# A change to a kernel

A Trainium2 kernel in Tile. Each change is traced through the code before it is run; then its result is given, and at the end why.

## The inputs

From the reference program:

~~~python
D_MODEL = 1024
BATCH = 1
SEQ = 1024
DEPTH = 2
GRID_W = 64
CTX_LEN = 256
N_MIXERS = 2
HEAD_DIM = 64
N_HEADS = D_MODEL // HEAD_DIM
A_KV_HEADS = 4
A_GROUPS = N_HEADS // A_KV_HEADS
A_WINDOW = 128
A_BLOCK = 128
A_INNER = N_HEADS * HEAD_DIM
A_KV_DIM = A_KV_HEADS * HEAD_DIM
A_IN_DIM = 2 * A_INNER + 2 * A_KV_DIM
B_KH_MAX = 8
B_KW = 16
B_QW = 16
B_REG_W = 2 * B_KW
B_INNER = N_HEADS * HEAD_DIM
B_IN_DIM = 4 * B_INNER
ROPE_BASE = 10000.0
LN_EPS = 1e-5
NEG_INF = -1e30
DEEPNORM_ALPHA = (2.0 * DEPTH) ** 0.25
DEEPNORM_BETA = (8.0 * DEPTH) ** -0.25
N_LAYERS_A = (DEPTH + 1) // 2
N_LAYERS_B = DEPTH // 2
kernel_name = "hybrid_window_gqa_neighbourhood_diffusion_trunk"
_drawn_inputs = setup_inputs
def setup_inputs(seed: int = 0) -> dict:
    key = jax.random.key(seed)
    ks = jax.random.split(key, 14)
    f32 = jnp.float32
    d = D_MODEL
    return {
        "x": jax.random.normal(ks[0], (BATCH, SEQ, d), f32),
        "c": jax.random.normal(ks[1], (BATCH, d), f32),
        "ctx": jax.random.normal(ks[2], (BATCH, CTX_LEN, d), f32),
        "c_ctx": jax.random.normal(ks[3], (d,), f32),
        "w_ada": jax.random.normal(ks[4], (DEPTH, d, 3 * d), f32) * d ** -0.5,
        "b_ada": 0.01 * jax.random.normal(ks[5], (DEPTH, 3 * d), f32),
        "ln_g": 1.0 + 0.05 * jax.random.normal(ks[6], (DEPTH, d), f32),
        "ln_b": 0.02 * jax.random.normal(ks[7], (DEPTH, d), f32),
        "a_w_in": jax.random.normal(ks[8], (N_LAYERS_A, d, A_IN_DIM), f32) * d ** -0.5,
        "a_w_out": jax.random.normal(ks[9], (N_LAYERS_A, A_INNER, d), f32) * (A_INNER ** -0.5 * DEEPNORM_BETA),
        "a_sink": 0.5 * jax.random.normal(ks[10], (N_LAYERS_A, N_HEADS), f32),
        "b_w_in": jax.random.normal(ks[11], (N_LAYERS_B, d, B_IN_DIM), f32) * d ** -0.5,
        "b_w_out": jax.random.normal(ks[12], (N_LAYERS_B, B_INNER, d), f32) * (B_INNER ** -0.5 * DEEPNORM_BETA),
        "b_rel_bias": 0.5 * jax.random.normal(ks[13], (N_LAYERS_B, N_HEADS, 2 * B_KH_MAX - 1, 2 * B_KW - 1), f32),
    }
def setup_inputs(seed=0):
    import zlib
    import numpy as np
    out = dict(_drawn_inputs(seed))
    spreads = {}
    factors = {'b_ada': 8.0, 'a_sink': 34.269, 'b_rel_bias': 4.999, 'ctx': 2.826}
    for name, (base, spread) in spreads.items():
        noise = np.random.default_rng([zlib.crc32(name.encode()), seed]).standard_normal(out[name].shape)
        drawn = base * np.exp(spread * noise) if base else spread * noise
        out[name] = __import__('jax').numpy.asarray(drawn.astype(out[name].dtype))
    for name, factor in factors.items():
        out[name] = (out[name] * factor).astype(out[name].dtype)
    return out
~~~

## The kernel

This version passes the check below. Parts that the changes do not touch are left out, as marked.

~~~python
import math
from contextlib import ExitStack, nullcontext
import ml_dtypes
import numpy as np
import concourse.bass as bass
import concourse.tile as tile
from concourse import bacc, mybir
from concourse.bass_utils import run_bass_kernel_spmd
F32 = mybir.dt.float32
F32R = mybir.dt.float32r
BF16 = mybir.dt.bfloat16
AF = mybir.ActivationFunctionType
ALU = mybir.AluOpType
PSUM = bass.MemoryType.PSUM
DRAM = bass.MemoryType.DRAM
P = 128
D = 1024
S = 1024
C = 256
T = S + C
NH = 16
KT = D // P
ALPHA = math.sqrt(2.0)
EPS = 1e-5
NEG = -1e30
SWAP = [(j + 16) % 32 for j in range(32)]
CHUNKS = ((0, 512), (512, 512), (1024, 256))
AHEAD_A, LIFT_A = 3, 80
AHEAD_B, LIFT_B = 3, 40
BARE_B = 108
GATED_LAST = 1 << 20
SEG = (7, 7, 7, 7, 7, 7, 6, 0)
def f32(ap):
    return ap.bitcast(F32)
class Split:
    def __init__(self, hi, lo):
        self.hi, self.lo = hi, lo
class Tokens:
    def __init__(self, pool, name):
        self.t = [
            [pool.tile([P, KT, n], F32R, tag=f"{x}{c}", bufs=1, name=f"{name}{x}{c}") for c, (_, n) in enumerate(CHUNKS)]
            for x in "hl"
        ]
    def at(self, kt, tok):
        c = min(tok.start // 512, 2)
        return [t[c][:, kt, tok.start - c * 512 : tok.stop - c * 512] for t in self.t]
class OutWeights:
    def __init__(self, pool, name):
        self.pool, self.name, self.t = pool, name, {}
    def half(self, nh):
        self.t[nh] = [self.pool.tile([P, KT, 512], F32R, tag=f"{x}{nh}", bufs=1, name=f"{self.name}{x}{nh}") for x in "hl"]
    def at(self, kt, sl):
        nh, c = sl.start // 512, sl.start // 512 * 512
        return [t[:, kt, sl.start - c : sl.stop - c] for t in self.t[nh]]
def build(tc, i, out):
    nc = tc.nc
    mm = nc.tensor.matmul
    dma = nc.sync.dma_start
    es = ExitStack()
    def pool(name, side="left", **kw):
        st = ExitStack()
        p = st.enter_context(tc.tile_pool(name=name, bufs=1, side=side, reuse_waits="tile", **kw))
        return p, st
    dr = es.enter_context(tc.tile_pool(name="dr", bufs=1, space=DRAM))
    ps = es.enter_context(tc.tile_pool(name="ps", bufs=1, space=PSUM))
    def psbig(name):
        return ps.tile([P, 1024], F32, tag="big", bufs=2, name=name)
    def psone(name):
        return ps.tile([P, 512], F32, tag="one", bufs=4, name=name)
    cp = es.enter_context(tc.tile_pool(name="cp", bufs=1, side="left"))
    cr, cr_st = pool("cr", "right")
    ident = cp.tile([P, P], F32, name="ident")
    cT = cp.tile([P, KT, 2], F32, name="cT")
    nc.scalar.dma_start(cT, i["cT"])
    bad = cp.tile([P, 64], F32, name="bad")[:, 0:52]
    sel = bad[:, 48:52]
    lnc = cp.tile([P, 2, KT], F32, name="lnc")
    half = cr.tile([P, 1], F32, name="half")
    nc.vector.memset(half, -0.5)
    dcol = cp.tile([P, 32, 2], F32, name="dcol")
    colA = cp.tile([P, 2, KT], F32, name="colA")
    colB = cp.tile([P, 2, KT], F32, name="colB")
    kdA = dr.tile([2, 256, T], F32, name="kdA")
    vdA = dr.tile([T, 4, P], F32, name="vdA")
    ogd = dr.tile([8, P, T], F32, name="ogdA")
    ogs = dr.tile([7, 2, P, S], F32, name="ogdB")
    zdd = dr.tile([S, D], F32, name="zdd")
    qdB = [dr.tile([2, P, S], F32, name=f"qdB{p}") for p in range(8)]
    kdB = [dr.tile([2, P, T], F32, name=f"kdB{p}") for p in range(8)]
    vdB = [dr.tile([T, 4, P], F32, name=f"vdB{q}") for q in range(4)]
    wp, wp_st = pool("wp", "left")
    def lift(n):
        return tc.high_priority(n) if n else nullcontext()
    def raw_tile(name):
        return wp.tile([P, 512], F32, tag="wraw", bufs=2, name=name)
    class Weights:
        def __init__(self, srcs):
            self.srcs = srcs
            self.raw, self.got = {}, {}
            self.nl = self.ns = 0
            self.cap = NA
        def load(self, upto):
            while self.nl < min(upto, self.cap):
                j = self.nl
                self.raw[j] = pp.tile([P, 512], F32, tag="wraw", bufs=4, name=f"wr{j}") if j < 8 else raw_tile(f"wr{j}")
                dma(self.raw[j], self.srcs[j])
                self.nl += 1
        def split(self, upto):
            while self.ns < min(upto, self.cap):
# ... lines 110 to 112 left out
                if j in VALUES:
                    t = pp.tile([P, 2, 512], F32R, tag="wada", bufs=10, name=f"wv{j}")
                    hi, lo = t[:, 0], t[:, 1]
                else:
                    hi = wp.tile([P, 512], F32R, tag="whi", bufs=4, name=f"wh{j}")
                    lo = wp.tile([P, 512], F32R, tag="wlo", bufs=4, name=f"wl{j}")
                nc.scalar.copy(hi, r)
                e = nc.vector if 0 < j < 8 or j >= NA and j % 2 else nc.gpsimd
                if j == 1:
                    self.second = lambda lo=lo, r=r, hi=hi: nc.vector.tensor_tensor(lo, r, f32(hi), ALU.subtract)
                else:
                    e.tensor_tensor(lo, r, f32(hi), ALU.subtract)
                self.got[j] = (hi, lo)
                self.ns += 1
    srcs, pos = [], {}
    def add_w(key, aps):
        pos[key] = len(srcs)
        srcs.extend(aps)
    KEYS, VALUES = (0, 1, 4, 5), (2, 3, 6, 7)
    for h in range(2):
        srcs.extend([i["wAk"][nt, h] for nt in range(2)] + [i["wAv"][2 * h + q] for q in range(2)])
    for p in range(8):
        add_w(("Aq", p), [i["wAq"][p, h] for h in range(2)])
        add_w(("Ag", p), [i["wAg"][p, h] for h in range(2)])
    NA = len(srcs)
    for p in range(8):
        add_w(("Bk", p), [i["wBk"][p, h] for h in range(2)])
        add_w(("Bq", p), [i["wBq"][p, h] for h in range(2)])
        if p % 2 == 0:
            add_w(("Bv", p // 2), [i["wBv"][p // 2, q] for q in range(4)])
        add_w(("Bg", p), [i["wBg"][p, h] for h in range(2)])
    w = Weights(srcs)
    def proj_pieces(j0, u, chunks, evac):
        pieces = []
        state = {}
        def piece(ci, t0, n, kq):
            def run():
                if ci == 0 and kq == 0:
                    w.split(j0 + 2)
                    w.split(j0 + 4)
                    w.load(j0 + 6)
                if kq == 0:
                    state["ps"] = psone(f"pj{j0}_{ci}")
                pt = state["ps"]
                for kt in (kq,):
                    hi, lo = w.got[j0 + kt // 4]
                    sl = slice((kt % 4) * P, (kt % 4 + 1) * P)
                    rh, rl = u.at(kt, slice(t0, t0 + n))
                    mm(pt[:, :n], hi[:, sl], rh, start=kt == 0, stop=False)
                    mm(pt[:, :n], hi[:, sl], rl, start=False, stop=False)
                    mm(pt[:, :n], lo[:, sl], rh, start=False, stop=kt == KT - 1)
                if kq == 7:
                    evac(pt, t0, n)
            return (3 * 0.425 * n, run)
        for ci, (t0, n) in enumerate(chunks):
            for kq in range(8):
                pieces.append(piece(ci, t0, n, kq))
        return pieces
    def vproj_pieces(j0, u, evac, b0=0):
        pieces = []
        state = {}
        def piece(b, t, kq):
            def run():
# ... lines 176 to 181 left out
                if t == 0 and kq == 0:
                    state[b] = psone(f"pv{j0}_{b}")
                pt = state[b][:, t * 256 : (t + 1) * 256]
                tok = slice((2 * b + t) * P, (2 * b + t + 1) * P)
                for kt in (2 * kq, 2 * kq + 1):
                    hi, lo = w.got[j0 + kt // 2 if j0 >= 0 else VALUES[kt // 2]]
                    sl = slice((kt % 2) * 256, (kt % 2 + 1) * 256)
                    lh, ll = u.at(kt, tok)
                    mm(pt, lh, hi[:, sl], start=kt == 0 and t == 0, stop=False)
                    mm(pt, lh, lo[:, sl], start=False, stop=False)
# ... lines 192 to 194 left out
            return (6 * 109, run)
        for bs in ((0, 1), (2,), (3,), (4,)) if b0 == 0 and j0 == pos["Bv", 0] else [(b,) for b in range(b0, 5)]:
            for kq in range(4):
                pieces += [piece(b, t, kq) for b in bs for t in range(2)]
        return pieces
    def st_tile(pl):
        return pl.tile([P, 2, 512], F32R, tag="st", bufs=2, name="st")
    def v_evac(pl, vd):
        def evac(pt, b):
            st = st_tile(pl)
            for t in range(2):
                v = st[:, t].rearrange("p (h l d) -> p h l d", h=4, l=2)
                src = pt[:, t * 256 : (t + 1) * 256].rearrange("p (h d) -> p h d", h=4)
                nc.scalar.activation(v[:, :, 0, :], src, AF.Copy, scale=0.5)
                nc.vector.scalar_tensor_tensor(v[:, :, 1, :], src, 0.5, f32(v[:, :, 0, :]), ALU.mult, ALU.subtract)
            t0 = 2 * b * P
            dma(vd[t0 : t0 + 2 * P].rearrange("(t p) h e -> p t (h e)", p=P), f32(st))
        return evac
    def g_evac(pl, g):
        def evac(pt, t0, n):
            th = pl.tile([P, 512], F32, tag="ra", bufs=1, name="th")
            nc.scalar.activation(th[:, :n], pt[:, :n], AF.Tanh, scale=0.5)
            nc.vector.scalar_tensor_tensor(
                g[:, t0 : t0 + n], th[:, :n], 1.0, pt[:, :n], ALU.add, ALU.mult
            )
        return evac
    def merge(att, fill, lead=0.0):
        ta = sum(a[0] for a in att) or 1.0
        tf = sum(f[0] for f in fill)
        ia = jf = 0
        ca = cf = 0.0
        while ia < len(att) or jf < len(fill):
            need = att[ia][2] if ia < len(att) and len(att[ia]) > 2 else 0
            if jf < len(fill) and (ia == len(att) or jf < need or cf - lead <= ca * (tf - lead) / ta):
                cf += fill[jf][0]
                fill[jf][1]()
                jf += 1
            else:
                ca += att[ia][0]
                att[ia][1]()
                ia += 1
    class Sub:
        pass
    def sm_first(pl, sc, width, bias, scale, init, name):
        s = Sub()
        s.w = width
        s.t = pl.tile([P, 656], F32, tag="s", bufs=3, name=f"s_{name}")
        st = pl.tile([P, 16], F32, tag="m", bufs=4, name=f"m_{name}")
        s.m, s.sum, s.rs = (st[:, x : x + 1] for x in range(3))
        outp, in1 = s.t[:, :width], bias
        if len(bias.shape) == 3:
            outp = outp.rearrange("p (a b) -> p a b", a=bias.shape[1])
            sc = sc.rearrange("p (a b) -> p a b", a=bias.shape[1])
        nc.vector.tensor_tensor_reduce(
            outp, sc, in1, scale, init if init is not None else 3e38, ALU.add, ALU.min, accum_out=s.m
        )
        n = width
        if init is not None:
            nc.gpsimd.tensor_copy(s.t[:, width : width + 1], init)
            n += 1
        nc.scalar.activation(s.t[:, :n], s.t[:, :n], AF.Exp, bias=s.m, scale=-1.0, accum_out=s.sum)
        return s
    def sm_second(s):
        nc.vector.reciprocal(s.rs, s.sum)
        nc.gpsimd.tensor_scalar(s.t[:, : s.w], s.t[:, : s.w], s.rs, 1.0, ALU.mult, ALU.mult)
    def sm_transpose(s, order, pt, hl, name):
        n = len(order)
        tp = psbig(f"T_{name}")
        for k, src in enumerate(order):
            nc.tensor.transpose(tp[:, k * P : (k + 1) * P], s.t[:, src * P : (src + 1) * P], ident)
        tv = tp[:, : n * P].rearrange("p (k q) -> p k q", k=n)
        a = name[0] == "A"
        with lift(20 if a else 0):
            nc.scalar.copy(pt.hi[:, :n, hl, :], tv)
        with lift(60 if a else 0):
            nc.vector.tensor_tensor(pt.lo[:, :n, hl, :], tv, f32(pt.hi[:, :n, hl, :]), ALU.subtract)
    def pt_tile(pl, name):
        return Split(
            pl.tile([P, 5, 2, P], F32R, tag="pth", bufs=2, name=f"pth_{name}"),
            pl.tile([P, 5, 2, P], F32R, tag="ptl", bufs=2, name=f"ptl_{name}"),
        )
    def wo_load(src, j):
        r = f32(wp.tile([P, 512], F32R, tag="whi" if j % 2 else "wlo", bufs=4, name=f"wor{j}"))
        dma(r, src[j % 8][:, HALVES[j // 8]])
        return r
    def wo_split(wo, r, j, engines):
        kt, sl = j % 8, HALVES[j // 8]
        if kt == 0:
            wo.half(j // 8)
        hi, lo = wo.at(kt, sl)
        nc.scalar.copy(hi, r)
        engines[j % len(engines)].tensor_tensor(lo, r, f32(hi), ALU.subtract)
    def wo_piece(wo, src, j):
        wo_split(wo, wo_load(src, j), j, (nc.gpsimd, nc.vector))
    def gate_rows(dst, src):
        pg = psbig("gate")
        for j in range(KT):
            nc.tensor.transpose(pg[:, j * P : (j + 1) * P], src[:, j : j + 1].to_broadcast([P, P]), ident)
        nc.scalar.copy(dst, pg)
    def og_load(b):
        rs = []
        for k0 in range(0, KT, 4):
            r = raw_tile("ogr").rearrange("p (k t) -> p k t", k=4)
            dma(r, ogd[k0 : k0 + 4, :, b * P : (b + 1) * P].rearrange("k p t -> p k t"))
            rs.append(r)
        return rs
    def ogs_load(b, alloc):
        o = []
        for k0 in range(0, KT - 1, 4):
            n = min(4, KT - 1 - k0)
            t = alloc(k0 // 4, n)
            for x in range(2):
                dma(f32(t[x]), ogs[k0 : k0 + n, x, :, b * P : (b + 1) * P].rearrange("k p t -> p k t"))
            o += [(t[0][:, k], t[1][:, k]) for k in range(n)]
        return o
    def og_home(pl, tag, bufs=1):
        t = pl.tile([P, 2, KT - 1, P], F32R, tag=tag, bufs=bufs, name="og")
        return lambda k, n: [t[:, x, 4 * k : 4 * k + n] for x in range(2)]
    def og_spare(k, n):
        return [
            wp.tile([P, 512], F32R, tag=x, bufs=4, name="og")[:, : n * P].rearrange("p (k t) -> p k t", k=n)
            for x in ("whi", "wlo")
        ]
    def og_split(pl, rs, tag):
        t = pl.tile([P, 2, KT, P], F32R, tag=tag, bufs=1, name="og")
        k0 = 0
        for r in rs:
            ks = slice(k0, k0 + r.shape[1])
            nc.scalar.copy(t[:, 0, ks], r)
            nc.vector.tensor_tensor(t[:, 1, ks], r, f32(t[:, 0, ks]), ALU.subtract)
            k0 = ks.stop
        return [(t[:, 0, k], t[:, 1, k]) for k in range(k0)]
    def og_small(rs):
        o = []
        for r in rs:
            n = r.shape[1]
            h, l = (
                wp.tile([P, 512], F32R, tag=x, bufs=4, name="og")[:, : n * P].rearrange("p (k t) -> p k t", k=n)
                for x in ("whi", "wlo")
            )
            nc.scalar.copy(h, r)
            nc.vector.tensor_tensor(l, r, f32(h), ALU.subtract)
            o += [(h[:, k], l[:, k]) for k in range(n)]
        return o
    HALVES = (slice(0, 512), slice(512, 1024))
    def part_of(y, sl):
        if len(y) == 3 and sl.start == 768:
            return y[2][:, : sl.stop - sl.start]
        nh, c = sl.start // 512, sl.start // 512 * 512
        return y[nh][:, sl.start - c : sl.stop - c]
    def out_part(y, sl, o, w, kts):
        yy = part_of(y, sl)
        for kt in kts:
            h, l = o[kt]
            wh, wl = w.at(kt, sl)
            mm(yy, h, wh, start=kt == 0, stop=False)
            mm(yy, h, wl, start=False, stop=False)
            mm(yy, l, wh, start=False, stop=kt == KT - 1)
    def ln_stats(pl, st):
        mv = pl.tile([P, 2], F32, tag="mv", bufs=2, name="mv")
        rs = pl.tile([P, 2], F32, tag="rsd", bufs=2, name="rsd")
        nc.vector.bn_aggr(mv, st)
        nc.vector.tensor_scalar(rs[:, 0:1], mv[:, 1:2], EPS, None, ALU.add)
        nc.gpsimd.tensor_tensor(rs[:, 1:2], rs[:, 0:1], half, ALU.pow)
        return mv, rs
    up, up_st = pool("uA", "left")
    uA = Tokens(up, "uA")
    ap_, ap_st = pool("apool", "right")
    pp, pp_st = pool("p0", "right")
    th0 = pp.tile([P, KT, 2], F32, name="th0")
    sil = pp.tile([P, KT, 32], F32, name="sil")
    nc.gpsimd.memset(sil, 0.0)
    zero = pp.tile([P, 512], BF16, name="zero")
    nc.vector.memset(zero, 0.0)
    def warm(out, n):
        for _ in range(n):
            mm(out, zero[:, 0:P], zero, start=True, stop=True)
    warm(psone("warm"), 12)
    nc.scalar.activation(th0, cT, AF.Tanh, scale=0.5)
    nc.vector.scalar_tensor_tensor(th0, th0, 1.0, cT, ALU.add, ALU.mult)
    nc.vector.tensor_scalar(sil[:, :, 0:2], th0, 0.5, None, ALU.mult)
    cos = ap_.tile([P, S], F32, name="cos")
    sin = ap_.tile([P, S], F32, name="sin")
    msk = ap_.tile([P, 1152], BF16, name="msk")
    nsk = ap_.tile([P, NH], F32, name="nsk")
    adc = pp.tile([P, KT, 2, 2], F32, name="adc")
    def rope_evac(store, pl, bufs):
        def evac(pt, t0, n):
            if t0 >= S:
                store(pt[:, :n], t0, n)
                return
            a = pl.tile([P, 512], F32, tag="ra", bufs=bufs, name="ra")
            b = pl.tile([P, 512], F32, tag="rb", bufs=bufs, name="rb")
            nc.vector.stream_shuffle(b, pt, SWAP)
            nc.vector.tensor_tensor(a, pt, cos[:, t0 : t0 + n], ALU.mult)
            nc.gpsimd.tensor_tensor(b, b, sin[:, t0 : t0 + n], ALU.mult)
            nc.vector.tensor_tensor(a, a, b, ALU.add)
            store(a, t0, n)
        return evac
    def k_store(nt):
        def store(src, t0, n):
            st = st_tile(pp)
            nc.scalar.copy(st[:, 0, :n], src)
            nc.vector.tensor_tensor(st[:, 1, :n], src, f32(st[:, 0, :n]), ALU.subtract)
            dma(kdA[:, nt * P : (nt + 1) * P, t0 : t0 + n].rearrange("l p t -> p l t"), f32(st[:, :, :n]))
        return store
# ... lines 401 to 404 left out
    def mod_load(kt, upto):
        wada[kt] = [pp.tile([P, 4, 2 * P], F32, tag="wada", bufs=10, name="wada") for _ in range(2)]
        for hf in range(2):
            dma(wada[kt][hf], i["wadaC"][kt, hf])
        if kt == 0:
            dma(bad, i["bada"])
            nc.vector.tensor_scalar(bad[:, 8:16], bad[:, 8:16], 1.0, None, ALU.add)
        w.load(upto)
        raws[kt] = pp.tile([P, T], F32, tag="hraw", bufs=4, name="hraw")
        dma(raws[kt], i["hT"][:, kt, :])
    def mod_rows(kt):
        ws = wada.pop(kt)
        burst = kt > 0
        for n, hf in enumerate((1, 0) if burst else (0, 1)):
            for r in range(2):
                for x in range(2):
                    for kh in range(2):
# ... lines 422 to 425 left out
                        )
                        if kt == 1 or burst and n + r + x + kh:
                            tc.keep_in_program_order(ins)
        rows[kt] = pp.tile([P, P], F32, tag="rows", bufs=2, name="rows")
# ... lines 430 to 432 left out
    def mod(kt):
        pa = kc[:, 768 + 4 * kt : 772 + 4 * kt]
        mm(pa, rows.pop(kt), sel, start=True, stop=True)
        ins = nc.vector.tensor_tensor(
            adc[:, kt],
            pa.rearrange("p (x v) -> p x v", x=2),
            bad[:, kt : kt + 9 : 8].unsqueeze(2).to_broadcast([P, 2, 2]),
            ALU.add,
        )
        if kt == 2:
            tc.keep_in_program_order(ins)
    def u_make(kt):
        r = raws.pop(kt)
        for c, (t0, n) in enumerate(CHUNKS):
            v, tok = c // 2, slice(t0, t0 + n)
            x = r[:, tok]
            sc, sh = adc[:, kt, 1, v : v + 1], adc[:, kt, 0, v : v + 1]
            if c == 0 and kt:
                nc.scalar.activation(x, x, AF.Identity, bias=sh, scale=sc)
            elif c == 2 and not kt:
                nc.gpsimd.tensor_scalar(x, x, sc, sh, ALU.mult, ALU.add)
            else:
                nc.vector.tensor_scalar(x, x, sc, sh, ALU.mult, ALU.add)
            if c == 1 and kt == 0:
                tc.keep_in_program_order(w.second())
            hi, lo = uA.at(kt, tok)
            nc.scalar.copy(hi, x)
            nc.vector.tensor_tensor(lo, x, f32(hi), ALU.subtract)
    def k_mm(kt, which=slice(None), fixed=False):
        ps = []
        for c, (t0, n) in enumerate(CHUNKS):
            for nt in range(2):
                hi, lo = w.got[KEYS[2 * (kt // 4) + nt]]
                sl = slice((kt % 4) * P, (kt % 4 + 1) * P)
                rh, rl = uA.at(kt, slice(t0, t0 + n))
                pt = kps[c, nt] if c < 2 else kc[:, nt * C : nt * C + C]
                ps.append((pt, hi[:, sl], rh, dict(start=kt == 0 and (c < 2 or nt == 0), stop=False)))
                ps.append((pt, lo[:, sl], rh, dict(start=False, stop=False)))
                ps.append((pt, hi[:, sl], rl, dict(start=False, stop=kt == KT - 1 and (c < 2 or nt == 1))))
        for p in ps[which]:
            ins = mm(*p[:3], **p[3])
            if fixed:
                tc.keep_in_program_order(ins)
    def v_mm(kt):
        hi, lo = w.got[VALUES[kt // 2]]
        sl = slice((kt % 2) * 256, (kt % 2 + 1) * 256)
        for t in range(4):
            lh, ll = uA.at(kt, slice(t * P, (t + 1) * P))
            pt = vps[:, t * 256 : (t + 1) * 256]
            mm(pt, lh, hi[:, sl], start=kt == 0 and t % 2 == 0, stop=False)
            mm(pt, lh, lo[:, sl], start=False, stop=False)
            mm(pt, ll, hi[:, sl], start=False, stop=kt == KT - 1 and t % 2 == 1)
# ... lines 485 to 515 left out
    dma(nsk, i["sink"])
    nc.vector.tensor_scalar(nsk, nsk, -1.0, None, ALU.mult)
    dma(msk, i["maskA"])
    dhalf = cp.tile([P, 24, 2], F32, name="dhalf")
    gh, sums = [], []
    def dot_sum():
        if sums:
            t, acc = sums.pop()
            tc.keep_in_program_order(nc.scalar.activation(t, t, AF.Copy, scale=0.5, accum_out=acc))
    def dot_half(h, j):
        def run():
            dot_sum()
            if j == 0:
                gh.clear()
                for v in range(2):
                    t = px.tile([P, 512], F32, tag=f"gh{v}", bufs=1, name="gh")
                    dma(t, bass.AP(i["cr"].tensor, v * D + h * 512, [[0, P], [1, 512]]))
                    th = px.tile([P, 512], F32, tag="gw", bufs=2, name="gth")
                    nc.scalar.activation(th, t, AF.Tanh, scale=0.5)
                    nc.vector.scalar_tensor_tensor(t, th, 1.0, t, ALU.add, ALU.mult)
                    gh.append(t)
            acc = dhalf if h else dcol
            t = px.tile([P, 512], F32, tag="gw", bufs=2, name="gw")
            dma(t, i["wadaT"][j, :, h * 512 : (h + 1) * 512])
            o = ap_.tile([P, 512], F32, tag="ra", bufs=1, name="gj")
            nc.vector.tensor_tensor_reduce(o, t, gh[0], 0.5, 0.0, ALU.mult, ALU.add, accum_out=acc[:, j, 0:1])
            nc.gpsimd.tensor_tensor(t, t, gh[1], ALU.mult)
            sums.append((t, acc[:, j, 1:2]))
        return (0.0, run, 0)
    def dots_end():
        dot_sum()
        for v in range(2):
            d = dcol[:, 0:24, v]
            nc.vector.tensor_tensor(d, d, dhalf[:, 0:24, v], ALU.add)
            nc.vector.tensor_tensor(d, d, bad[:, 16:40], ALU.add)
            shift, scale = dcol[:, 8:16, v], dcol[:, 16:24, v]
            nc.vector.scalar_tensor_tensor(colA[:, v, :], scale, 1.0, lnc[:, 0, :], ALU.add, ALU.mult)
            nc.vector.scalar_tensor_tensor(colB[:, v, :], scale, 1.0, lnc[:, 1, :], ALU.add, ALU.mult)
            nc.vector.tensor_tensor(colB[:, v, :], colB[:, v, :], shift, ALU.add)
    dots = [dot_half(h, j) for h in range(2) for j in range(24)]
    evs = []
    for c, (t0, n) in enumerate(CHUNKS):
        for nt in range(2):
            pt = kps[c, nt] if c < 2 else kc[:, nt * C : nt * C + C]
            evs.append((1.0, lambda nt=nt, pt=pt, t0=t0, n=n: rope_evac(k_store(nt), pp, 2)(pt, t0, n)))
    merge(evs, [])
    for b in range(2):
        v_evac(pp, vdA)(vps[:, b * 512 : (b + 1) * 512], b)
    merge([], vproj_pieces(-1, uA, v_evac(pp, vdA), 2))
    pp_st.close()
    pq, pq_st = pool("attA", "right")
    qA, gA, kA, vA = {}, {}, {}, {}
    def q_store(p):
        def store(src, t0, n):
            if t0 == 0:
                for h in range(2):
                    qA[2 * p + h] = pq.tile([P, T], F32R, tag="qA", bufs=4, name=f"qA{2 * p + h}")
            for h in range(2):
                q = qA[2 * p + h]
                a = slice(h * 64, h * 64 + 64)
                b = slice(64 - h * 64, 128 - h * 64)
                nc.scalar.copy(q[a, t0 : t0 + n], src[a])
                nc.vector.tensor_tensor(q[b, t0 : t0 + n], src[a], f32(q[a, t0 : t0 + n]), ALU.subtract)
        return store
    def qprojA(p):
        return proj_pieces(pos["Aq", p], uA, CHUNKS, rope_evac(q_store(p), ap_, 1))
    def gprojA(p):
        def gev(pt, t0, n):
            if t0 == 0:
                gA[p] = pq.tile([P, T], F32, tag="gA", bufs=2, name=f"gA{p}")
            g_evac(ap_, gA[p])(pt, t0, n)
        return proj_pieces(pos["Ag", p], uA, CHUNKS, gev)
    def k_load(kv, l):
        k = pq.tile([P, T], F32R, tag="kA", bufs=3, name=f"kA{kv}_{l}")
        for x in range(2):
            dma(f32(k[x * 64 : x * 64 + 64]), kdA[l, kv * 64 : kv * 64 + 64, :])
        kA[kv, l] = k
    def v_loadA(kv):
        v = pq.tile([P, 10, P], F32R, tag="vA", bufs=2, name=f"vA{kv}")
        dma(f32(v), vdA[:, kv, :].rearrange("(t p) e -> p t e", p=P))
        vA[kv] = v
    subsA = [(p, b, h) for p in range(8) for b in range(10) for h in range(2)]
    stA, ptA, pvA = {}, {}, {}
    def tilesA(b):
        if b >= 8:
            return [8, 9]
        return list(range(max(0, b - 1), min(8, b + 2))) + [8, 9]
    def qkA(k):
        p, b, h = subsA[k]
        q = qA[2 * p + h]
        sc = psbig(f"S_A{k}")
        ql = q[:, b * P : (b + 1) * P]
        n = len(tilesA(b)) * P - 256
        for l in range(2):
            kk = kA[p // 2, l]
            if n:
                t0 = tilesA(b)[0] * P
                mm(sc[:, 512 - n : 512], ql, kk[:, t0 : t0 + n], start=l == 0, stop=l == 1)
            mm(sc[:, 512:768], ql, kk[:, S:T], start=l == 0, stop=l == 1)
        if b == 0:
            m = msk[:, 128:640]
        elif b == 7:
            m = msk[:, 640:1152]
        elif b >= 8:
            m = msk[:, 384:640]
        else:
# ... lines 622 to 625 left out
    def trA(k):
        p, b, h = subsA[k]
        if h == 0:
            ptA[p, b] = pt_tile(px, f"A{k}")
        s = stA.pop(k)
        sm_transpose(s, list(range(s.w // P)), ptA[p, b], h, f"A{k}")
    def pvA_fn(p, b, part):
        if b % 2 == 0 and part == 0:
            pvA[p] = psone(f"pvA{p}_{b}")
        o = pvA[p][:, (b % 2) * 256 : (b % 2) * 256 + 256]
        tl = tilesA(b)
        pt = ptA[p, b]
        for k, t in enumerate(tl):
            x = (pt.lo if part else pt.hi)[:, k].rearrange("p h q -> p (h q)")
            mm(o, vA[p // 2][:, t, :], x, start=k == 0 and not part, stop=part == 1 and k == len(tl) - 1)
        if not part:
            return
        del ptA[p, b]
        if b % 2 == 1:
            tmp = px.tile([P, 2, P], F32, tag="otmp", bufs=1, name="otmp")
            pv = pvA[p].rearrange("p (b h q) -> p b h q", b=2, h=2)
            heads = [(h, slice(h * 64, h * 64 + 64)) for h in range(2)]
            for h, hs in heads:
                nc.scalar.copy(tmp[hs], pv[64:128, :, h, :])
            for h, hs in heads:
                nc.vector.tensor_tensor(tmp[hs], pv[0:64, :, h, :], tmp[hs], ALU.add)
            tok = slice((b - 1) * P, (b + 1) * P)
            g = gA[p][:, tok]
            nc.gpsimd.tensor_tensor(g, tmp.rearrange("p b q -> p (b q)"), g, ALU.mult)
            if p == 7:
                dma(ogd[p][:, tok], g)
            elif b == 9:
                dma(ogd[p], gA[p])
    def att_steps(subs, qk, st, tr, pv, last_of_unit, costs, need, ahead, rise, split=False):
        seq = []
        n = len(subs)
        for k in range(-ahead, n + 2 + split):
            row = []
            def t_piece(k=k):
                if k + 1 < n:
                    with lift(rise(k)):
                        sm_second(st[k + 1])
                if k >= 0:
                    tr(k)
            def s_piece(k=k):
                qk(k + ahead)
            def v_piece(k=k):
                pv(k - 2)
            def v_first(k=k):
                pv(k - 2, 0)
            def v_second(k=k):
                pv(k - 3, 1)
            if -1 <= k < n:
                row.append((costs[0] if k >= 0 else 0.0, t_piece, 0))
            if k + ahead < n:
                row.append((costs[1], s_piece, 0))
            if split and 0 <= k - 2 < n and last_of_unit(k - 2):
                row.append((costs[2] / 2, v_first, 0))
            elif split and k - 3 >= 0 and last_of_unit(k - 3):
                row.append((costs[2] / 2, v_second, need(k - 3, k + ahead)))
            elif not split and k - 2 >= 0 and last_of_unit(k - 2):
                row.append((costs[2], v_piece, need(k - 2, k + ahead)))
            seq.append(row)
        return seq
    G7_AT = (8, 24, 40)
    def needA(k, kq):
        p, b, _ = subsA[k]
        if b % 2 == 0 or p != min(kq // 20, 7):
            return 0
        c = (b >= 4) + (b >= 8)
        return G7_AT[c] if p == 7 else 8 * (c + 1)
    rowsA = att_steps(
        subsA, qkA, stA, trA, lambda k, x: pvA_fn(*subsA[k][:2], x), lambda k: subsA[k][2] == 1,
        (545, 545, 1090), needA, AHEAD_A, lambda k: LIFT_A, True,
    )
    k_load(0, 0)
    k_load(0, 1)
    v_loadA(0)
    merge([], qprojA(0))
    px, px_st = pool("attA2", "right")
    for p in range(8):
        att = [x for row in rowsA[p * 20 : (p + 1) * 20] for x in row]
        if p % 2 == 0 and p:
            k_load(p // 2, 1)
        if p % 2 == 1 and p < 7:
            att.insert(20, (0.0, lambda p=p: k_load(p // 2 + 1, 0), 0))
            att.insert(24, (0.0, lambda p=p: v_loadA(p // 2 + 1), 0))
        if p < 7:
            n = len(att)
            for g in range(SEG[p]):
                att.insert(3 + g * (n // SEG[p] + 1), dots.pop(0))
            if not dots:
                att.append((0.0, dots_end, 0))
            merge(att, gprojA(p) + qprojA(p + 1), lead=0.0)
        else:
            att += [x for row in rowsA[8 * 20 :] for x in row]
            g7, fill = gprojA(7), []
            woA = OutWeights(up, "woA")
            for n, piece in enumerate(g7):
                fill.append(piece)
                if n >= 8:
                    fill.append((200.0, lambda j=n - 8: wo_piece(woA, i["wAo"], j)))
            assert len(fill) == G7_AT[2]
            oA0, yA0, zA0 = [], [], []
            def og_first():
                oA0.extend(og_small(og_load(0)))
                yA0.extend(psone(f"yA0_{nh}") for nh in range(2))
                for sl, x in zip(HALVES, ("whi", "wlo")):
                    zA0.append(f32(wp.tile([P, 512], F32R, tag=x, bufs=4, name="zA0")))
                    dma(zA0[-1], i["htok"][0][:, sl])
            fill.append((0.0, og_first))
            for n in range(2 * KT):
                fill.append((300.0, lambda n=n: out_part(yA0, HALVES[n // KT], oA0, woA, (n % KT,))))
            gts = up.tile([P, 2, D], F32, tag="l2", bufs=1, name="gates")
            att.insert(-8, (0.0, lambda: gate_rows(gts[:, 0], dcol[:, 0:8, 0]), 0))
            merge(att[:-6], fill, lead=1500.0)
            gate_rows(gts[:, 1], dcol[:, 0:8, 1])
            raw = og_load(1)
            merge(att[-6:], [])
    px_st.close()
    pq_st.close()
# ... lines 747 to 749 left out
    oa, oa_st = pool("outA", "right")
    w.cap = len(srcs)
    w.split(NA + 4)
    def u_from(b, zn):
        v = 1 if b >= 8 else 0
        tok = slice(b * P, (b + 1) * P)
        for hf in range(2):
            ks = slice(4 * hf, 4 * hf + 4)
            ut = oa.tile([P, 4, P], F32, tag="ut", bufs=1, name="ut")
# ... lines 759 to 762 left out
            for k in range(4):
                kt = 4 * hf + k
                src, dst = tp[:, k * P : (k + 1) * P], ut[:, k, :]
                if b < 8:
                    src = src.rearrange("p (r j c) -> p j r c", r=2, c=8)
                    dst = dst.rearrange("p (j r c) -> p j r c", r=2, c=8)
                nc.vector.tensor_scalar(dst, src, colA[:, v, kt : kt + 1], colB[:, v, kt : kt + 1], ALU.mult, ALU.add)
            for c in range(2) if b < 8 else (2,):
                if b < 8:
# ... lines 772 to 775 left out
                else:
                    src = ut
                    hi, lo = uB.at(ks, tok)
                nc.scalar.copy(hi, src)
                nc.gpsimd.tensor_tensor(lo, src, f32(hi), ALU.subtract)
    pend = None
    for b in range(10):
        z = oa.tile([P, D], F32, tag="z", bufs=2, name="z")
# ... lines 784 to 798 left out
        for sl, yy, x in zip(HALVES, yh, zA0) if b == 0 else ((slice(0, D), y, z),):
            nc.vector.tensor_tensor(yy, yy, g[:, sl], ALU.mult)
            nc.vector.scalar_tensor_tensor(z[:, sl], x, ALPHA, yy, ALU.mult, ALU.add)
        st = oa.tile([P, 2, 6], F32, tag="stat", bufs=2, name="stat")
        for nh in range(2):
            nc.vector.bn_stats(st[:, nh, :], z[:, HALVES[nh]])
        mv, rs = ln_stats(oa, st)
        nc.vector.scalar_tensor_tensor(rs[:, 0:1], mv[:, 0:1], -1.0, rs[:, 1:2], ALU.mult, ALU.mult)
        nc.scalar.activation(z, z, AF.Identity, bias=rs[:, 0:1], scale=rs[:, 1:2])
        if b < 8:
            dma(zdd[b * P : (b + 1) * P, :], z)
        pend = (b, z)
    def k_evac(dst, pl):
        def evac(pt, t0, n):
            st = st_tile(pl[-1])
            nc.scalar.activation(st[:, 0, :n], pt[:, :n], AF.Copy, scale=0.125)
            nc.vector.scalar_tensor_tensor(st[:, 1, :n], pt[:, :n], 0.125, f32(st[:, 0, :n]), ALU.mult, ALU.subtract)
            dma(dst[:, :, t0 : t0 + n].rearrange("l p t -> p l t"), f32(st[:, :, :n]))
        return evac
    def q_evac(dst, pl):
        def evac(pt, t0, n):
            st = st_tile(pl[-1])
            nc.scalar.copy(st[:, 0, :n], pt[:, :n])
            nc.vector.tensor_tensor(st[:, 1, :n], pt[:, :n], f32(st[:, 0, :n]), ALU.subtract)
            dma(dst[:, :, t0 : t0 + n].rearrange("l p t -> p l t"), f32(st[:, :, :n]))
        return evac
    evp = [oa]
    k0 = proj_pieces(pos["Bk", 0], uB, CHUNKS, k_evac(kdB[0], evp))
    q0 = proj_pieces(pos["Bq", 0], uB, CHUNKS[:2], q_evac(qdB[0], evp))
    for _, f in k0[:16]:
        f()
# ... lines 830 to 836 left out
    mskB = bp.tile([P, 2, 384], BF16, name="mskB")
    dma(mskB, i["maskB"])
    bias = [bp.tile([P, 2, 640], F32, name=f"bias{n}") for n in range(2)]
    for t in bias:
        nc.gpsimd.memset(t[:, :, 384:640], 0.0)
    gB = {}
    def gprojB(p):
        def gev(pt, t0, n):
            if t0 == 0:
                gB[p] = bp.tile([P, S], F32, tag="gB", bufs=2, name=f"gB{p}")
            g_evac(bp, gB[p])(pt, t0, n)
        return proj_pieces(pos["Bg", p], uB, CHUNKS[:2], gev)
    def kqvB(p):
        if p == 0:
            r = q0[8:] + k0[16:]
        else:
            r = proj_pieces(pos["Bk", p], uB, CHUNKS, k_evac(kdB[p], evp))
            r += proj_pieces(pos["Bq", p], uB, CHUNKS[:2], q_evac(qdB[p], evp))
        if p % 2 == 0:
            r += vproj_pieces(pos["Bv", p // 2], uB, v_evac(bp, vdB[p // 2]))
        return r
    qB, kB, vB, eB = {}, {}, {}, {}
    def head_load(h):
        p, a = h // 2, h % 2
        q = bp.tile([P, S], F32R, tag="qB", bufs=2, name=f"qB{h}")
# ... lines 862 to 864 left out
        for l in range(2):
            k = bp.tile([P, T], F32R, tag=f"kB{l}", bufs=2, name=f"kB{h}_{l}")
# ... lines 867 to 869 left out
        v = bp.tile([P, 10, P], F32R, tag="vB", bufs=2, name=f"vB{h}")
        dma(f32(v), vdB[h // 4][:, h % 4, :].rearrange("(t p) e -> p t e", p=P))
        vB[h] = v
    def e_load(h):
        e = bp.tile([P, 16, 31], F32, tag="er", bufs=2, name=f"er{h}")
        dma(e.rearrange("p a b -> p (a b)"), bass.AP(i["rel"].tensor, h * 32 * 31, [[31, 16], [1, 8], [1, 16 * 31]]))
        eB[h] = e
    def rev(a, n):
        return slice(a, a - n if a >= n else None, -1)
    def bias_make(h):
        e = eB.pop(h)
        for x in range(2):
            for d in range(3):
                ds = slice(d * P, (d + 1) * P)
                nc.vector.tensor_tensor(
                    bias[h % 2][:, x, ds].rearrange("p (a b) -> p a b", b=8),
                    e[:, rev(15, 16), rev(23 - 8 * d, 8)],
                    mskB[:, x, ds].rearrange("p (a b) -> p a b", b=8),
                    ALU.add,
                )
    subsB = [(h, jp, r) for h in range(NH) for jp in range(4) for r in range(2)]
# ... lines 891 to 897 left out
        t0, t1 = max(j - 1, 0) * P, min(j + 2, 8) * P
# ... lines 899 to 908 left out
    def trB(k):
        h, jp, r = subsB[k]
        if r == 0:
            t = bp.tile([P, 2, 5, 2, P], F32R, tag="pt", bufs=2, name=f"pt_B{k}")
            ptB[h, jp] = Split(t[:, 1], t[:, 0])
            bothB[h, jp] = t
        s = stB.pop(k)
        j = 2 * jp + r
        order = [0, 1, 2, 3] if j == 0 else [2, 3, 0, 1] if j == 7 else [1, 2, 3, 4, 0] if r == 0 else [0, 1, 3, 4, 2]
        sm_transpose(s, order, ptB[h, jp], r, f"B{k}")
    later = []
    def pvB_fn(h, jp):
# ... lines 921 to 923 left out
        pt, both = ptB.pop((h, jp)), bothB.pop((h, jp))
        v = vB[h]
        ov = o.rearrange("p (r x q) -> p r x q", r=2, x=2)
        own = [(r, v[:, t, :]) for r, t in ((0, 2 * jp - 1), (1, 2 * jp + 2)) if 0 <= t < 8]
        side = h < 14 and len(own) == 2
        if side:
            for r, vt in own:
                mm(ov[:, r], vt, both[:, :, 4, r, :], start=r == 0, stop=False)
        for k, t in enumerate((2 * jp, 2 * jp + 1, 8, 9)):
            for n, x in enumerate((pt.hi, pt.lo)):
                mm(ov[:, :, 1], v[:, t, :], x[:, k], start=not side and k + n == 0, stop=k == 3 and n == 1)
                if not side and k == 0:
                    for r, vt in own:
                        mm(ov[:, r, 1], vt, x[:, 4, r, :], start=False, stop=False)
        p, a = h // 2, h % 2
        hs = slice(a * 64, a * 64 + 64)
        tmp = bp.tile([P, 2, P], F32, tag="otmp", bufs=1, name="otmp")
        ins = nc.scalar.copy(tmp[hs], ov[64:128, :, 1])
        if h >= 14:
            tc.keep_in_program_order(ins)
        for x in range(0 if side else 1, 2):
            nc.vector.tensor_tensor(tmp[hs], ov[0:64, :, x], tmp[hs], ALU.add)
        g = gB[p][hs, 2 * jp * P : 2 * (jp + 1) * P]
        nc.gpsimd.tensor_tensor(g, tmp[hs].rearrange("p r q -> p (r q)"), g, ALU.mult)
        if p == 7 and a == 1:
            later.append(lambda: for_last(slice(2 * jp * P, 2 * (jp + 1) * P)))
        elif a == 1 and jp % 2:
            toks = [slice((jp - 1) * 256, (jp + 1) * 256)] if p < 6 else [slice(x * 256, x * 256 + 256) for x in (jp - 1, jp)]
            later.extend(lambda tok=tok: gated_parts(p, tok) for tok in toks)
    def gated_parts(p, tok):
        st = st_tile(bp)
        st = st[:, :, 0 : tok.stop - tok.start]
        nc.scalar.copy(st[:, 0], gB[p][:, tok])
        nc.vector.tensor_tensor(st[:, 1], gB[p][:, tok], f32(st[:, 0]), ALU.subtract)
        dma(ogs[p][:, :, tok].rearrange("x p t -> p x t"), f32(st))
    def for_last(tok):
        nc.scalar.copy(o7[:, 0, tok], gB[7][:, tok])
        e = nc.gpsimd if tok.stop < S else nc.vector
        e.tensor_tensor(o7[:, 1, tok], gB[7][:, tok], f32(o7[:, 0, tok]), ALU.subtract)
# ... lines 963 to 965 left out
    def woB_loads(js, homes):
        js = list(js)
        for home in homes:
            t = f32(home())
            for c in range(t.shape[1] // 512):
                j = js.pop(0)
                worB[j] = t[:, c * 512 : c * 512 + 512]
                dma(worB[j], i["wBo"][j % KT][:, HALVES[j // KT]])
    def woB_split(j):
        if j % KT == 0:
            woB.half(j // KT)
        r = worB.pop(j)
        hi, lo = woB.at(j % KT, HALVES[j // KT])
        nc.scalar.copy(hi, r)
        nc.vector.tensor_tensor(lo, r, f32(hi), ALU.subtract)
    def wide_home():
        return bp.tile([P, D], F32, tag="gsil", bufs=1, name="worB")
    def raw_home():
        return raw_tile("worB")
    def small_home(x):
        return lambda: wp.tile([P, 512], F32R, tag=x, bufs=4, name="worB")
    def q_home():
        return bp.tile([P, S], F32R, tag="qB", bufs=2, name="worB")
    def k_home():
        return bp.tile([P, T], F32R, tag="kB0", bufs=2, name="worB")
# ... lines 991 to 1006 left out
    def start_B():
        head_load(0)
# ... lines 1009 to 1011 left out
    gsil = bp.tile([P, D], F32, tag="gsil", bufs=1, name="gsil")
    gwB = {}
    def gate_load(j, x):
        gwB[j, x] = bp.tile([P, 512], F32, tag="gwB", bufs=1, name=f"gwB{j}_{x}")
        if j < 0:
            if x == 0:
                dma(gsil, bass.AP(i["cr"].tensor, 0, [[0, P], [1, D]]))
        else:
            dma(gwB[j, x], i["wadaT"][24 + j][:, HALVES[x]])
    def gate_dot(j, x):
        t = gwB.pop((j, x))
        g, acc = gsil[:, HALVES[x]], dcol[:, 24 + j, 0:1]
        if j < 0:
            nc.scalar.activation(t, g, AF.Tanh, scale=0.5)
            nc.vector.scalar_tensor_tensor(g, t, 1.0, g, ALU.add, ALU.mult)
            return
        nc.vector.tensor_tensor_reduce(t, t, g, 0.5, acc if x else 0.0, ALU.mult, ALU.add, accum_out=acc)
        if j == KT - 1 and x:
            nc.vector.tensor_tensor(dcol[:, 24:32, 0], dcol[:, 24:32, 0], bad[:, 40:48], ALU.add)
# ... lines 1031 to 1052 left out
    def grid_rows(t, b):
        return t.rearrange("(r c) d -> r c d", c=64)[:, 8 * b : 8 * b + 8, :]
    o7 = ub.tile([P, 2, S], F32R, tag="h2", bufs=1, name="o7")
    y0, o0, y1, o1 = [], [], [], []
    def og_first():
        o0.extend(ogs_load(0, og_home(ub, "l2")))
        y0.append(psone("yB0_0"))
    def og_next():
        o1.extend(ogs_load(1, og_spare))
        y1.append(psone("yB1_0"))
    def y_first(y, o, kt, nh):
        out_part(y, HALVES[nh], o, woB, (kt,))
    def need7(x):
        return x if len(x) < 3 else (x[0], x[1], len(fill7) if x[2] == GATED_LAST else 0)
    att = [need7(x) for x in attB[last:]]
    fill = []
# ... lines 1069 to 1076 left out
        fill.append((680.0, lambda y=y, o=o, kt=n % (KT - 1): y_first(y, o, kt, 0)))
# ... lines 1078 to 1094 left out
    for j in range(4):
        t = ob.tile([P, D], F32, name=f"vec{j}")
# ... lines 1097 to 1101 left out
    for b in range(8):
        x = ob.tile([P, D], F32, tag="x", bufs=3, name="x")
        dma(x, grid_rows(zdd, b))
        tok = slice(b * P, (b + 1) * P)
# ... lines 1106 to 1115 left out
        if b == 0:
            g1 = ob.tile([P, D], F32, name="g1")
            gate_rows(g1, dcol[:, 24:32, 0])
        z = ob.tile([P, D], F32, tag="z", bufs=3, name="z")
        st = ob.tile([P, 3, 6], F32, tag="stat", bufs=2, name="stat")
# ... lines 1121 to 1137 left out
def halves(w):
    n = w.shape[1] // P
    return np.ascontiguousarray(w.reshape(2, 4, P, n, P).transpose(3, 0, 2, 1, 4)).reshape(n, 2, P, 512)
def quarters(w):
    n = w.shape[1] // 256
    return np.ascontiguousarray(w.reshape(4, 2, P, n, 256).transpose(3, 0, 2, 1, 4)).reshape(n, 4, P, 512)
# ... lines 1144 to 1149 left out
        pos = (t // 64 if e < 32 else t % 64).astype(np.float32)
# ... lines 1151 to 1170 left out
def kernel(x, c, ctx, c_ctx, w_ada, b_ada, ln_g, ln_b, a_w_in, a_w_out, a_sink, b_w_in, b_w_out, b_rel_bias):
# ... lines 1172 to 1178 left out
    sel = np.kron(np.eye(2, dtype=np.float32), np.tile(np.eye(32, 2, dtype=np.float32), (2, 1)))
# ... lines 1180 to 1210 left out
    ins = {
        k: nc.dram_tensor(f"in_{k}", a.shape, mybir.dt.from_np(a.dtype), kind="ExternalInput").ap() for k, a in arrays.items()
    }
    o = nc.dram_tensor("out_h", (S, D), F32, kind="ExternalOutput").ap()
# ... lines 1215 to 1219 left out
~~~

## The check

Each version is built for the chip and then run in the instruction-level simulator with its race detector on. The run must end, and the outputs must be finite and agree with the reference within bounds. A version can fail by a data race, a semaphore race, a deadlock, NaN or inf, wrong values, a read of memory that it has not written, or a refusal by the build. The simulator fills memory that was never written with NaN and refuses most reads of bytes that still belong to an earlier tile. Tile gives a tile its slot at its first write; tiles of one tag take their slots in the order in which the code first writes them, while other ready work may be reordered; a deadlock over slots is found when the kernel is built.

## Change 1, to the kernel above

~~~diff
--- before.py
+++ after.py
@@ -131,9 +131,11 @@
     KEYS, VALUES = (0, 1, 4, 5), (2, 3, 6, 7)
     for h in range(2):
         srcs.extend([i["wAk"][nt, h] for nt in range(2)] + [i["wAv"][2 * h + q] for q in range(2)])
-    for p in range(8):
-        add_w(("Aq", p), [i["wAq"][p, h] for h in range(2)])
-        add_w(("Ag", p), [i["wAg"][p, h] for h in range(2)])
+    for p in range(9):
+        if p < 8:
+            add_w(("Aq", p), [i["wAq"][p, h] for h in range(2)])
+        if p:
+            add_w(("Ag", p - 1), [i["wAg"][p - 1, h] for h in range(2)])
     NA = len(srcs)
     for p in range(8):
         add_w(("Bk", p), [i["wBk"][p, h] for h in range(2)])
@@ -225,7 +227,8 @@
         ca = cf = 0.0
         while ia < len(att) or jf < len(fill):
             need = att[ia][2] if ia < len(att) and len(att[ia]) > 2 else 0
-            if jf < len(fill) and (ia == len(att) or jf < need or cf - lead <= ca * (tf - lead) / ta):
+            free = jf < len(fill) and (ia == len(att) or len(fill[jf]) < 3 or fill[jf][2]())
+            if free and (ia == len(att) or jf < need or cf - lead <= ca * (tf - lead) / ta):
                 cf += fill[jf][0]
                 fill[jf][1]()
                 jf += 1
@@ -580,6 +583,19 @@
     def qprojA(p):
         return proj_pieces(pos["Aq", p], uA, CHUNKS, rope_evac(q_store(p), ap_, 1))
     def gprojA(p):
+        def gate(pt, t0, n):
+            th = ap_.tile([P, 512], F32, tag="ra", bufs=1, name="th")
+            nc.scalar.activation(th[:, :n], pt[:, :n], AF.Tanh, scale=0.5)
+            nc.vector.scalar_tensor_tensor(th[:, :n], th[:, :n], 1.0, pt[:, :n], ALU.add, ALU.mult)
+            g = gA[p][:, t0 : t0 + n]
+            nc.gpsimd.tensor_tensor(g, g, th[:, :n], ALU.mult)
+            if t0 >= S:
+                dma(ogd[p], gA[p])
+        if p < 7:
+            pieces = proj_pieces(pos["Ag", p], uA, CHUNKS, gate)
+            for c, b in enumerate((3, 7, 9)):
+                pieces[8 * c + 7] += (lambda b=b: (p, b) in summed,)
+            return pieces
         def gev(pt, t0, n):
             if t0 == 0:
                 gA[p] = pq.tile([P, T], F32, tag="gA", bufs=2, name=f"gA{p}")
@@ -596,6 +612,7 @@
         vA[kv] = v
     subsA = [(p, b, h) for p in range(8) for b in range(10) for h in range(2)]
     stA, ptA, pvA = {}, {}, {}
+    summed = set()
     def tilesA(b):
         if b >= 8:
             return [8, 9]
@@ -647,15 +664,17 @@
             heads = [(h, slice(h * 64, h * 64 + 64)) for h in range(2)]
             for h, hs in heads:
                 nc.scalar.copy(tmp[hs], pv[64:128, :, h, :])
+            tok = slice((b - 1) * P, (b + 1) * P)
+            if p < 7 and b == 1:
+                gA[p] = pq.tile([P, T], F32, tag="gA", bufs=2, name=f"gA{p}")
+            g = gA[p][:, tok]
+            to = tmp if p == 7 else g.rearrange("p (b q) -> p b q", b=2)
             for h, hs in heads:
-                nc.vector.tensor_tensor(tmp[hs], pv[0:64, :, h, :], tmp[hs], ALU.add)
-            tok = slice((b - 1) * P, (b + 1) * P)
-            g = gA[p][:, tok]
-            nc.gpsimd.tensor_tensor(g, tmp.rearrange("p b q -> p (b q)"), g, ALU.mult)
+                nc.vector.tensor_tensor(to[hs], pv[0:64, :, h, :], tmp[hs], ALU.add)
+            summed.add((p, b))
             if p == 7:
+                nc.gpsimd.tensor_tensor(g, tmp.rearrange("p b q -> p (b q)"), g, ALU.mult)
                 dma(ogd[p][:, tok], g)
-            elif b == 9:
-                dma(ogd[p], gA[p])
     def att_steps(subs, qk, st, tr, pv, last_of_unit, costs, need, ahead, rise, split=False):
         seq = []
         n = len(subs)
@@ -687,13 +706,12 @@
                 row.append((costs[2], v_piece, need(k - 2, k + ahead)))
             seq.append(row)
         return seq
-    G7_AT = (8, 24, 40)
+    G7_AT = (16, 32, 48)
     def needA(k, kq):
         p, b, _ = subsA[k]
         if b % 2 == 0 or p != min(kq // 20, 7):
             return 0
-        c = (b >= 4) + (b >= 8)
-        return G7_AT[c] if p == 7 else 8 * (c + 1)
+        return G7_AT[(b >= 4) + (b >= 8)] if p == 7 else 0
     rowsA = att_steps(
         subsA, qkA, stA, trA, lambda k, x: pvA_fn(*subsA[k][:2], x), lambda k: subsA[k][2] == 1,
         (545, 545, 1090), needA, AHEAD_A, lambda k: LIFT_A, True,
@@ -703,6 +721,7 @@
     v_loadA(0)
     merge([], qprojA(0))
     px, px_st = pool("attA2", "right")
+    rest = []
     for p in range(8):
         att = [x for row in rowsA[p * 20 : (p + 1) * 20] for x in row]
         if p % 2 == 0 and p:
@@ -716,10 +735,12 @@
                 att.insert(3 + g * (n // SEG[p] + 1), dots.pop(0))
             if not dots:
                 att.append((0.0, dots_end, 0))
-            merge(att, gprojA(p) + qprojA(p + 1), lead=0.0)
+            g = gprojA(p)
+            merge(att, rest + qprojA(p + 1) + g[:16], lead=0.0)
+            rest = g[16:]
         else:
             att += [x for row in rowsA[8 * 20 :] for x in row]
-            g7, fill = gprojA(7), []
+            g7, fill = gprojA(7), rest
             woA = OutWeights(up, "woA")
             for n, piece in enumerate(g7):
                 fill.append(piece)
~~~

### Trace

1. The hunks in order.
   - `srcs`: weight order becomes Aq0, Aq1, Ag0, Aq2, Ag1, ..., Aq7, Ag6, Ag7. It touches the `whi`/`wlo`/`wraw` slots and `pos`.
   - `merge`: a fill item may carry a third member, a callable that must return true before the item is taken, unless `ia == len(att)`.
   - `gprojA`: for p < 7 the evacuation computes th (tag `ra`) and multiplies gA[p] in place on GpSimd, storing `ogd[p]` at t0 = 1024. Pieces 7, 15 and 23 are gated on (p,3), (p,7) and (p,9).
   - `summed`: a new Python set.
   - `pvA_fn`: for p < 7, gA[p] is allocated at b = 1 and receives the head sums directly. For p = 7 the multiply and store stay as before.
   - `G7_AT` is (16, 32, 48), and `needA` returns 0 for p < 7.
   - Main loop: the fill is `rest + qprojA(p + 1) + g[:16]`, then `rest = g[16:]`. For p = 7, fill starts as `rest`.

2. Does the weight order match use? Issue order is q0; q1, g0[:16]; g0[16:], q2, g1[:16]; and so on to g6[16:], g7. Each projection's first piece calls `w.split(j0 + 4)`. At q0 j0 = 8, so tiles 8 to 11 are Aq0 and Aq1. At q1 j0 = 10 and tiles 12, 13 (Ag0) take the slots of Aq0, whose matmuls are all issued. At q2 j0 = 14 and tiles 16, 17 (Ag1) take the slots of 12, 13. The last users of those, g0[16:], precede q2 in the fill. The last pair is Ag7, and its split is capped by NA. The four `whi` slots suffice. Lines 110 to 112, inside `split`, are not shown.

3. Do the new constants agree with the last fill? `rest` is g6[16:], 8 pieces. g7 chunk 0 brings it to 16. Chunk 1 adds 8 pieces and 8 `wo_piece` items, giving 32, and chunk 2 gives 48. `assert len(fill) == G7_AT[2]` holds.

4. Could the gate stop `merge` for ever? If the callable is false, `free` is false and an attention item is taken. Once att is exhausted, `ia == len(att)` makes `free` true. The loop always ends. The same clause means that a gated item is run at the end of att whether or not its condition holds, so each gate has to be satisfied inside its own merge call. Printed fill items elsewhere are pairs; the left-out fill lines are not judged.

5. Operand legality of the direct sum. `nc.vector.tensor_tensor(to[hs], pv[0:64, :, h, :], tmp[hs], ALU.add)` has one PSUM input, one SBUF input and an SBUF output of shape [64, 2, 128]. The Trainium skill's PSUM page allows one tensor input from PSUM for VectorE. `g.rearrange("p (b q) -> p b q", b=2)` on 256 columns matches. The new GpSimd multiply has both operands in SBUF, so that engine's PSUM ban is not touched.

6. In which merge does each sum occur? `att_steps` runs k from -3, so row index = k + 3. With split, `v_second` for sub s runs at k = s + 3, row s + 6. Merge p takes `rowsA[p * 20 : (p + 1) * 20]`. For p = 0 the second half of block b has s = 2b + 1:
   - (0,1): s = 3, row 9, merge 0.
   - (0,3): s = 7, row 13, merge 0.
   - (0,5): s = 11, row 17, merge 0.
   - (0,7): s = 15, row 21, merge 1.
   - (0,9): s = 19, row 25, merge 1.
   As a cross-check, `needA` tests `kq // 20` with kq = k + 3, the row index, and 21 // 20 = 1. So a (0,7) sum lies outside merge 0 in the old code's reckoning too.

7. Do the gates fall in the right merges? Piece 7, on (0,3), is in merge 0 and the sum is at row 13: satisfied. Piece 23 is in `rest`, at position 7 of merge 1, and (0,9) is at row 5 there: satisfied. Piece 15 is the last member of `g[:16]`, the last fill item of merge 0, and its callable asks for (0,7), first added at row 1 of merge 1. The callable stays false through all of merge 0. At the end `ia == len(att)` lets it through.

8. What does piece 15 then read? It has kq = 7 of chunk 1, so it calls `gate(pt, 512, 512)`. There `g = gA[p][:, t0 : t0 + n]` is columns 512 to 1023, read by `nc.gpsimd.tensor_tensor(g, g, th[:, :n], ALU.mult)`. The sums into gA[0] issued so far are block pairs (0,1), (0,3) and (0,5), covering columns 0 to 767. Columns 768 to 1023 get their sums only from (0,7), whose `tok = slice(6 * P, 8 * P)` comes one merge later.

9. Could reordering bring the sum ahead of the read? In program order the read precedes the write, so the tracked dependency is write-after-read and holds the sum behind the multiply. No schedule that respects it supplies the bytes. gA[0] is a tile allocated at (0,1) in `attA`, and no memset or other writer touches those columns. They are either never written or bytes of an earlier tile, possibly one of the closed `p0` pool on the same side.

10. A middle trip, p = 3: (3,7) is row 60 + 21 = 81, in merge 4, while g3[15] is at the end of merge 3. The same read occurs, now in a slot used by gA[1]. At p = 6, (6,7) is row 141, in merge 7, and again g6[15] precedes it. The fault recurs for all seven pairs. Were the read tolerated, the later sum would overwrite columns 768 to 1023 without any gate, and `ogd[p]` would be wrong there.

11. Slots of gA. gA[p + 2] is first written at row 9 of merge p + 2, and the store of gA[p] is issued with `rest` in merge p + 1. Two buffers do not form a cycle. For p = 7, gA[7] is written by fill item 16, and (7,1) at row 9 has need 16. (6,9) at row 5 has by then opened the gate in `rest`. That end is consistent.

12. Scratch tag `ra`, bufs 1, serves rope, the dots and th in turn. Each is written and consumed within one piece, so no wait circles back.

13. Weighing. The certain fault is piece 15 of `gprojA(0)`: its multiply reads gA[0] columns 768 to 1023 before any write, on every schedule. It comes before the wrong values of step 10 can reach an output. Weight order, gates 7 and 23, constants and slots closed. The forecast is a failure on a read of unwritten or foreign tile bytes, with NaN or wrong values as the less likely way of being reported.

Verdict before the run: it reads memory that it has not written, or goes out of bounds (chance of passing: 3 in 100).

### Result

The version read memory that it had not written, or went out of bounds.

~~~text
RuntimeError: Attempt to read data for sbuf tensor gA0_1404 (id: 172) accessed memory that's potentially conflicting with
  - st_968 (line 203, 
~~~

## Trying a fix

Steps 6 to 8 hold the fault: `gA0_1404` in the message is gA[0], and `st_968` an earlier `st` tile under its unwritten columns; the message is cut after "line 203". Cutting at 8 puts piece 15 behind (p,7); `G7_AT` must follow the 16-piece `rest`.

~~~diff
--- before.py
+++ after.py
@@ -707,5 +707,5 @@
             seq.append(row)
         return seq
-    G7_AT = (16, 32, 48)
+    G7_AT = (24, 40, 56)
     def needA(k, kq):
         p, b, _ = subsA[k]
@@ -737,6 +737,6 @@
                 att.append((0.0, dots_end, 0))
             g = gprojA(p)
-            merge(att, rest + qprojA(p + 1) + g[:16], lead=0.0)
-            rest = g[16:]
+            merge(att, rest + qprojA(p + 1) + g[:8], lead=0.0)
+            rest = g[8:]
         else:
             att += [x for row in rowsA[8 * 20 :] for x in row]
~~~

Piece 7 stays behind (p,3) at row 13 of its merge; pieces 15 and 23 meet (p,7) at row 1 and (p,9) at row 5 of the next. The last fill counts 16 + 8, then 16 and 16: 24, 40, 56, so the assert holds. The remaining `g` pieces still precede the next q projection, which keeps the weight slots in order. The remaining risk is a slot deadlock or a race that the refused read hid; a pass is likely. Chance of passing: 83 in 100.

The patched version passed the check.

The pass bears out the cause and, through the assert, the count 56; 24 and 40 rest on the count of the pieces. The patched version was not run on a chip. The patch cures the fault: piece 15 now waits for its sum inside the merge that holds it. It gives up more than the order needs, as pieces 8 to 14 carry no gate and no longer fill merge p. A cut at 15 with `G7_AT` at (17, 33, 49) would move fewer; no run tested it.

## Why change 1 failed

The rule that decides the case is the check's: most reads of bytes that still belong to an earlier tile are refused, this multiply's among them. Before the change the gate pieces wrote gA[p] first; `needA`, or the end of the merge, put them ahead of each multiply in `pvA_fn`.

By the code a chip would be harmed (not run): the multiply comes first, the later sum overwrites columns 768 to 1023 ungated, and `ogd[p]` receives them.

The trace in hindsight. The forecast of the trace was right, and steps 6 to 8 decided it. Rows 13, 17, 21 and 25, the later cases 81 and 141, and the fill counts 16, 32 and 48 all recount. The message settles what step 9 left open: the bytes belonged to an earlier tile, which fits the suspected `p0` pool. The ungated overwrite of step 10 was a second consequence of the same order; the patched version does not have it, since the sum now precedes the multiply. Step 2 left the hidden lines of `split` unjudged, and the verdict did not rest on them.

To carry over. When deferred work is gated on a condition and the loop drops the gate once its main list is empty, compute for each gated item whether the event that satisfies it lies in the same call or an earlier one. Here the row index of the sum against the 20 rows per merge decides.
